# A change to a kernel

A Trainium2 kernel in Tile for eight cores. Each change is traced through the code before it is run; then its result is given, and at the end why.

## The inputs

From the reference program:

~~~python
D_MODEL = 1024
BATCH = 1
SEQ = 512
DEPTH = 1
CHUNK = 64
ATT_HEADS = 8
ATT_KV_HEADS = 2
HEAD_DIM = 64
WINDOW = 128
WIN_CHUNKS = WINDOW // CHUNK
ATT_WIDTH = ATT_HEADS * HEAD_DIM
KV_WIDTH = ATT_KV_HEADS * HEAD_DIM
SSD_INNER = D_MODEL
SSD_HEAD_DIM = 64
SSD_HEADS = SSD_INNER // SSD_HEAD_DIM
SSD_GROUPS = 2
SSD_STATE = 64
CONV_WIDTH = 4
SSD_CONV_DIM = SSD_INNER + 2 * SSD_GROUPS * SSD_STATE
DT_MIN = 0.001
DT_MAX = 0.1
N_EXPERT_GROUPS = 4
EXPERTS_PER_GROUP = 8
N_EXPERTS = N_EXPERT_GROUPS * EXPERTS_PER_GROUP
TOP_K_INNER = 2
D_FF_EXPERT = 256
PLE_DIM = 256
LN_EPS = 1e-5
RMS_EPS = 1e-5
DN_ALPHA = (2 * DEPTH) ** 0.25
DN_BETA = (8 * DEPTH) ** -0.25
NEG_INF = -1e30
IN_PROJ_DIM = ATT_WIDTH + 2 * KV_WIDTH + SSD_INNER + SSD_CONV_DIM + SSD_HEADS + 2 * D_MODEL
kernel_name = 'hybrid_swa_ssd_hmoe_deepnorm'
~~~

The reference program's inputs, by name, type and shape, before any split over the cores:

~~~text
x: bfloat16 [1, 512, 1024]
p: bfloat16 [1, 1, 512, 256]
ln0_w: bfloat16 [1024]
ln0_b: bfloat16 [1024]
w_in: bfloat16 [1, 1024, 5136]
b_gate: bfloat16 [1, 2, 1024]
conv_w: bfloat16 [1, 4, 1280]
conv_b: bfloat16 [1, 1280]
dt_bias: bfloat16 [1, 16]
a_log: bfloat16 [1, 16]
d_skip: bfloat16 [1, 16]
ssd_norm_w: bfloat16 [1, 1024]
sinks: bfloat16 [1, 8]
w_out_attn: bfloat16 [1, 512, 1024]
w_out_ssd: bfloat16 [1, 1024, 1024]
w_out: bfloat16 [1, 1024, 1024]
ln1_w: bfloat16 [1, 1024]
ln1_b: bfloat16 [1, 1024]
w_router_group: bfloat16 [1, 1024, 4]
b_router_group: bfloat16 [1, 4]
w_router_expert: bfloat16 [1, 1024, 32]
b_router_expert: bfloat16 [1, 32]
w_exp_gate: bfloat16 [1, 4, 8, 1024, 256]
w_exp_up: bfloat16 [1, 4, 8, 1024, 256]
w_exp_down: bfloat16 [1, 4, 8, 256, 1024]
w_ple: bfloat16 [1, 256, 1024]
w_ple_gate: bfloat16 [1, 1024, 1024]
b_ple_gate: bfloat16 [1, 1024]
ln2_w: bfloat16 [1, 1024]
ln2_b: bfloat16 [1, 1024]
~~~

## The kernel

This version passes the check below. Parts that the changes do not touch are left out, as marked.

~~~python
import numpy as np
import ml_dtypes
from concourse import mybir
import concourse.bass as bass
BF = mybir.dt.bfloat16
F32 = mybir.dt.float32
AF = mybir.ActivationFunctionType
OP = mybir.AluOpType
AX = mybir.AxisListType
C8 = ("core_a", "core_b", "hbm")
GROUPS = [list(range(8))]
ALPHA = 2.0 ** 0.25
NEG = -1e30
CAP = 64
def input_shard_spec():
    exp = (None, ("core_a", "core_b"), "hbm", None, None)
    return {
        "p": (None, None, C8, None),
        "b_gate": (None, None, C8),
        "dt_bias": (None, C8),
        "a_log": (None, C8),
        "d_skip": (None, C8),
        "sinks": (None, C8),
        "w_exp_gate": exp,
        "w_exp_up": exp,
        "w_exp_down": exp,
    }
def _consts():
    i = np.arange(128)
    ident = np.eye(128, dtype=np.float32)
    ustrict = (i[:, None] < i[None, :]).astype(np.float32)
    uincl = (i[:, None] <= i[None, :]).astype(np.float32)
    ones = np.ones((128, 384), np.float32)
    iota = np.broadcast_to(np.arange(CAP, dtype=np.float32), (128, CAP))
# ... lines 35 to 50 left out
def kernel(tc, ins, outs):
    E = mybir.EngineType
    with tc.manual_schedule(engines={E.Activation, E.PE, E.DVE, E.SP}):
        _body(tc, ins, outs)
def _body(tc, ins, outs):
# ... lines 56 to 62 left out
    wpool_cm = tc.tile_pool(name="w", bufs=1)
    p1_cm = tc.tile_pool(name="ps1", bufs=1, space=bass.MemoryType.PSUM)
    pp_cm = tc.tile_pool(name="ps", bufs=7, space=bass.MemoryType.PSUM)
    with wpool_cm as W, pp_cm as PP, p1_cm as P1:
        def ps(name, shape=(128, 512), dt=F32):
            return PP.tile(list(shape), dt, tag="ps", name=name)
        def ps1(name, shape=(128, 512), dt=F32):
            return P1.tile(list(shape), dt, tag="ps1", name=name)
# ... lines 71 to 74 left out
        def sb(name, shape, dt=BF):
            return W.tile(list(shape), dt, name=name, tag="t_" + share.get(name, name))
        xx = sb("xx", [128, 2, 4, 1024])
        x, xn = xx[:, 0], xx[:, 1]
        xv = ins["x"][0].rearrange("(b p) d -> p b d", p=128)
# ... lines 80 to 110 left out
        ident, uincl, ones_b = (cb[:, 128 * j:128 * (j + 1)] for j in range(3))
        ux = cb[:, 128:640]
        maskneg, ustr = cb[:, 640:768], cb[:, 768:896]
        iota = cb[:, 896:896 + CAP]
        sel = cb[:, 896 + CAP:896 + CAP + 256].rearrange("p (b t) -> p b t", b=4)
        identf, swapf = (cf[:, 128 * j:128 * (j + 1)] for j in range(2))
# ... lines 117 to 133 left out
        def big(out, in_, depth=3, after=None):
            i = nc.sync.dma_start(out=out, in_=in_)
            for j in ([flight[-depth]] if len(flight) >= depth else []) + ([after] if after is not None else []):
                tc.add_manual_dep(i.ins, j.ins.name, mybir.DependencyInfo(mybir.DependencyClass.Sync, mybir.DependencyReason.DATA), reason="bounded prefetch")
            flight.append(i)
# ... lines 139 to 151 left out
        xo = sb("xo", [128, 512])
# ... lines 153 to 161 left out
        wrb = sb("wrb", [128, 8, 36])
        gd(out=wrb[:, :, 0:4], in_=ins["w_router_group"][0].rearrange("(k p) c -> p k c", p=128))
        gd(out=wrb[:, :, 4:36], in_=ins["w_router_expert"][0].rearrange("(k p) c -> p k c", p=128))
        rb = sb("rb", [1, 36])
# ... lines 166 to 172 left out
        po = sb("po", [64, 256])
        gd(out=po[:], in_=ins["p"][0, 0])
        cn = sb("cn", [128, 8], F32)
# ... lines 176 to 179 left out
        xp = sb("xp", [128, 2, 516])
        nc.vector.memset(xp[:, :, 0:3], 0.0)
        def warm(name, n):
            pw_ = ps1("warm" + name)
            for _ in range(n):
                nc.tensor.matmul(pw_[:], one5[:, 0:128], one5[:], start=True, stop=True)
        def rstd_act(var_ap, out_ap, scale=1.0):
            nc.scalar.activation(out_ap, var_ap, AF.Ln, scale=scale, bias=cn[0:out_ap.shape[0], 0:1])
            nc.scalar.activation(out_ap, out_ap, AF.Exp, scale=-0.5)
# ... lines 189 to 193 left out
        vf = sb("vf", [128, 56], F32)
        def stats0(b):
            for c in range(2):
                nc.vector.bn_stats(st0[:, b, c, :], x[:, b, 512 * c:512 * c + 512])
            nc.vector.bn_aggr(mv0[:, b, :], st0[:, b].rearrange("p a c -> p (a c)"))
        warm("0", 8)
        pT = [ps("pT%d" % u, [128, 2, 512], BF) for u in range(4)]
        pva = ps1("pva", [128, 50], BF)
        def norm0(b):
            nc.vector.tensor_scalar(xn[:, b, :], x[:, b, :], mv0[:, b, 0:1], rs0[:, b:b + 1], OP.subtract, OP.mult)
        def trans0(b):
            for k in range(8):
                nc.tensor.transpose(pT[k // 2][:, k % 2, 128 * b:128 * b + 128], xn[:, b, 128 * k:128 * k + 128], ident)
# ... lines 207 to 215 left out
        stats0(3)
        nc.vector.tensor_copy(vf[:, 0:16], pva[:, 0:16])
        rstd_act(mv0[:, 3, 1:2], rs0[:, 3:4])
        nc.vector.tensor_scalar(mv0[:, 2, :], sa0[:], 1.0 / 1024, None, OP.mult)
# ... lines 220 to 227 left out
        trans0(2)
        for k in range(8):
            src = pT[k // 2][:, k % 2, :]
            if k in (0, 3, 6):
                nc.scalar.activation(hT[:, k, :], src, AF.Identity, scale=vf[:, k:k + 1], bias=vf[:, 8 + k:9 + k])
            else:
                nc.vector.tensor_scalar(hT[:, k, :], src, vf[:, k:k + 1], vf[:, 8 + k:9 + k], OP.mult, OP.add)
        nc.tensor.transpose(pva[:, 16:50], vr[:], ident[0:34, 0:34])
        nc.vector.tensor_copy(vf[:, 16:50], pva[:, 16:50])
        psr = ps1("psr", [128, 7])
        nc.tensor.matmul(psr[:], ones_b[0:1, :], srow[:, 0:7], start=True, stop=True)
        sv = sb("sv", [128, 8], F32)
        nc.vector.tensor_copy(sv[:, 0:2], psr[:, 0:2])
# ... lines 241 to 243 left out
        nc.vector.tensor_copy(sv[:, 6:7], psr[:, 6:7])
        def proj(name, w):
            pt = ps(name)
            for k in range(8):
                nc.tensor.matmul(pt[:], w[:, k, :], hT[:, k, :], start=(k == 0), stop=(k == 7))
            return pt
        pvd = ps("pvd", [128, 4, 66])
        for b in range(4):
            for k in range(8):
# ... lines 253 to 262 left out
        nc.scalar.activation(d2[:], d1[:], AF.Abs)
        nc.scalar.activation(d3[:], d2[:], AF.Exp, scale=-1.0)
        nc.scalar.activation(d2[:], d3[:], AF.Ln, bias=1.0)
        nc.scalar.preload_act_table_set("exp_and_others")
# ... lines 267 to 269 left out
        nc.vector.scalar_tensor_tensor(dtt[:], d1[:], 0.0, d2[:], OP.max, OP.add)
        nc.vector.scalar_tensor_tensor(dA[:], dtt[:], -1.0, sv[:, 2:4].unsqueeze(1).to_broadcast([128, 4, 2]), OP.mult, OP.mult)
        nc.vector.tensor_copy(dAb[:, 0], dA[:])
        nc.vector.tensor_tensor(dAb[:, 1], dA[:], dAb[:, 0], OP.subtract)
        qT = sb("qT", [64, 512])
        kT = sb("kT", [64, 512])
        nc.scalar.activation(qT[:], pqk[0:64, :], AF.Copy)
        nc.vector.tensor_copy(kT[:], pqk[64:128, :])
        px = proj("px", wx)
        nc.scalar.activation(xp[:, 0, 3:515], px[:], AF.Copy)
        pac = ps1("pac", [128, 4, 2])
        for i in range(2):
            nc.tensor.matmul(pac[:], uincl, dAb[:, i], start=(i == 0), stop=False, skip_group_check=True)
        for c in range(3):
            for i in range(2):
                nc.tensor.matmul(pac[:, c + 1:4, :], ones_b, dAb[:, i, c:c + 1, :].to_broadcast([128, 3 - c, 2]), start=False, stop=(c == 2 and i == 1), skip_group_check=True)
        nac = sb("nac", [128, 4, 2], F32)
        nc.vector.tensor_scalar(nac[:], pac[:], -1.0, None, OP.mult)
        prow = [ps("prow0"), ps("prow1")]
        rowm = sb("rowm", [128, 2, 4, 128], F32)
        LL = sb("LL", [128, 2, 1280])
        offs = [0, 512, 896, 1152]
        def prow_mm(h):
            for c in range(4):
                for i in range(2):
                    nc.tensor.matmul(prow[h][:, 128 * c:512], dAb[:, i, c, h:h + 1].to_broadcast([128, 128]), ux[:, 0:512 - 128 * c], start=(c == 0 and i == 0), stop=(c == 3 and i == 1), skip_group_check=True)
        def rowmask(h):
            nc.vector.tensor_tensor(rowm[:, h], prow[h][:].rearrange("p (b l) -> p b l", b=4), maskneg.unsqueeze(1).to_broadcast([128, 4, 128]), OP.add)
        def decay(h):
            for q in range(4):
                if q < 3:
                    nc.scalar.activation(LL[:, h, offs[q] + 128:offs[q] + 512 - 128 * q], prow[h][:, 128 * (q + 1):512], AF.Exp, bias=nac[:, q, h:h + 1])
                nc.scalar.activation(LL[:, h, offs[q]:offs[q] + 128], rowm[:, h, q, :], AF.Exp, bias=nac[:, q, h:h + 1])
        prow_mm(0)
        rowmask(0)
        decay(0)
        sc = sb("sc", [128, 4, 256], F32)
        nc.gpsimd.memset(sc[:, 0, 0:128], NEG)
        psc = [ps("psc0", [128, 2, 256]), ps("psc1", [128, 2, 256])]
        for i in range(4):
            k0 = max(0, 128 * (i - 1))
            c0 = 128 if i == 0 else 0
            nc.tensor.matmul(psc[i // 2][:, i % 2, c0:256], qT[:, 128 * i:128 * i + 128], kT[:, k0:128 * (i + 1)], start=True, stop=True)
        prow_mm(1)
        pbc = proj("pbc", wbc)
        nc.vector.scalar_tensor_tensor(sc[:, 0, 128:256], psc[0][:, 0, 128:256], 0.125, ab[:, 128:256], OP.mult, OP.add)
        nc.vector.scalar_tensor_tensor(sc[:, 1, :], psc[0][:, 1, :], 0.125, ab[:, 0:256], OP.mult, OP.add)
        nc.vector.scalar_tensor_tensor(sc[:, 2:4, :], psc[1][:], 0.125, ab[:, 0:256].unsqueeze(1).to_broadcast([128, 2, 256]), OP.mult, OP.add)
        rowmask(1)
        dg = sb("dg", [128, 2, 4, 128])
        for c in range(2):
            for j in range(4):
                nc.vector.tensor_scalar(dg[:, c, j, :], ident, vf[:, 16 + 4 * c + j:17 + 4 * c + j], None, OP.mult)
        mx = sb("mx", [128, 4], F32)
        nmx = sb("nmx", [128, 4], F32)
        es = sb("es", [128, 4], F32)
        sm = sb("sm", [128, 4], F32)
        nc.vector.tensor_reduce(mx[:], sc[:], AX.X, OP.max)
        nc.vector.tensor_scalar(nmx[:], mx[:], sv[:, 6:7], -1.0, OP.max, OP.mult)
        nc.vector.tensor_copy(xp[:, 1, 3:515], pbc[:])
        hbg = sb("hbg", [128, 2], F32)
        nc.vector.tensor_scalar(hbg[:], vf[:, 24:26], 0.5, None, OP.mult)
        nc.vector.tensor_scalar(dts[:], dtt[:], 0.0625, None, OP.mult)
        ddg = sb("ddg", [128, 128])
        nc.vector.tensor_scalar(ddg[:], ident, sv[:, 4:5], None, OP.mult)
        nc.scalar.activation(es[:], nmx[:], AF.Exp, bias=sv[:, 6:7])
        pe = sb("pe", [128, 4, 256])
        for i in range(4):
            nc.scalar.activation(pe[:, i, :], sc[:, i, :], AF.Exp, bias=nmx[:, i:i + 1], accum_out=sm[:, i:i + 1])
        pair_n = []
        def pair_stats(src, mv):
            st = sb("stp%d" % len(pair_n), [128, 12], F32)
            pair_n.append(1)
            nc.vector.bn_stats(st[:, 0:6], src)
            psw = ps1("psw%d" % len(pair_n), [128, 6])
            nc.tensor.matmul(psw[:], swapf, st[:, 0:6], start=True, stop=True)
            nc.vector.tensor_copy(st[:, 6:12], psw[:])
            nc.vector.bn_aggr(mv, st[:])
        def conv(name, c):
            pt = ps(name)
            for j in range(4):
                nc.tensor.matmul(pt[:], dg[:, c, j, :], xp[:, c, j:j + 512], start=(j == 0), stop=False)
            nc.tensor.matmul(pt[:], cbr[:, 128 * c:128 * c + 128], one5[0:1, :], start=False, stop=True)
            return pt
        pcx = conv("pcx", 0)
        pcb = conv("pcb", 1)
        pz = proj("pz", wz)
        xsT = sb("xsT", [128, 512])
        thx = sb("thx", [128, 512])
        Bt = sb("Bt", [64, 512])
        Ct = sb("Ct", [64, 512])
        thb = sb("thb", [128, 512])
        nc.scalar.activation(thx[:], pcx[:], AF.Tanh, scale=0.5)
        nc.vector.scalar_tensor_tensor(xsT[:], thx[:], 1.0, pcx[:], OP.add, OP.mult)
        nc.scalar.activation(thb[:], pcb[:], AF.Tanh, scale=0.5)
        nc.vector.scalar_tensor_tensor(Bt[:], thb[0:64, :], 1.0, pcb[0:64, :], OP.add, OP.mult)
        nc.vector.scalar_tensor_tensor(Ct[:], thb[64:128, :], 1.0, pcb[64:128, :], OP.add, OP.mult)
        decay(1)
        nc.vector.tensor_tensor(sm[:], sm[:], es[:], OP.add)
        nc.vector.reciprocal(es[:], sm[:])
        for i in range(4):
            nc.vector.tensor_scalar(pe[:, i, :], pe[:, i, :], es[:, i:i + 1], None, OP.mult)
        pxs = ps("pxs", [128, 4, 128], BF)
        for b in range(4):
            nc.tensor.transpose(pxs[:, b, :], xsT[:, 128 * b:128 * b + 128], ident)
        pg = [ps("pg0"), ps("pg1"), ps("pg2", [128, 256])]
        gap = [pg[0][:], pg[1][:, 0:384], pg[2][:], pg[1][:, 384:512]]
        for q in range(4):
            nc.tensor.matmul(gap[q], Bt[:, 128 * q:128 * q + 128], Ct[:, 128 * q:512], start=True, stop=True)
        pT2 = ps("pT2", [128, 8, 128], BF)
        for i in range(4):
            if i > 0:
                nc.tensor.transpose(pT2[:, 2 * i, :], pe[:, i, 0:128], ident)
            nc.tensor.transpose(pT2[:, 2 * i + 1, :], pe[:, i, 128:256], ident)
        xdt = sb("xdt", [128, 4, 2, 64])
        nc.vector.tensor_tensor(xdt[:], pxs[:].rearrange("p b (h e) -> p b h e", h=2), dts[:].unsqueeze(3).to_broadcast([128, 4, 2, 64]), OP.mult)
        MM = sb("MM", [128, 2, 1280])
        Gb = sb("Gb", [128, 1280])
# ... lines 388 to 403 left out
        pgt = [None, None]
        def gate_act(j):
            nc.scalar.activation(s1g[:, :, 64 * j:64 * j + 64], pgt[j][:].rearrange("p (s t) -> p s t", s=8), AF.Tanh, scale=0.5, bias=hbg[:, j:j + 1])
        pgt[0] = proj("pgt0", wg[:, 0])
        py = ps("py")
        nc.tensor.matmul(py[:], ddg[:], xsT[:], start=True, stop=False, skip_group_check=True)
        for q in range(4):
            n = 512 - 128 * q
            for h in range(2):
                nc.tensor.matmul(py[64 * h:64 * h + 64, 128 * q:512], xdt[:, q, h, :], MM[:, h, offs[q]:offs[q] + n], start=False, stop=(q == 3), skip_group_check=True)
        pat = ps("pat")
        for i in range(4):
            if i > 0:
                nc.tensor.matmul(pat[:, 128 * i:128 * i + 128], v[:, i - 1].rearrange("p u d -> p (u d)"), pTs[:, 2 * i, :], start=True, stop=False)
            nc.tensor.matmul(pat[:, 128 * i:128 * i + 128], v[:, i].rearrange("p u d -> p (u d)"), pTs[:, 2 * i + 1, :], start=(i == 0), stop=True)
        nc.vector.tensor_tensor(s1y[:], py[:].rearrange("p (s t) -> p s t", s=8), sz[:].rearrange("p (s t) -> p s t", s=8), OP.mult)
        nc.scalar.activation(s1t[:], pat[:].rearrange("p (s t) -> p s t", s=8), AF.Copy)
        pgt[1] = proj("pgt1", wg[:, 1])
        for j in range(2):
            gate_act(j)
        nc.scalar.preload_act_table_set("natural_log_exp_and_others")
        mvo = sb("mvo", [128, 2], F32)
        rso = sb("rso", [128, 1], F32)
        ho = sb("ho", [128, 512], F32)
        pair_stats(xo[:], mvo[:])
        nc.gpsimd.tensor_scalar(rso[:], mvo[:, 1:2], 1e-5, None, OP.add)
        nc.gpsimd.tensor_tensor(rso[:], rso[:], cn[:, 1:2], OP.pow)
        nc.vector.scalar_tensor_tensor(ho[:], xo[:], mvo[:, 0:1], rows["ln0_w"][:], OP.subtract, OP.mult)
        nc.vector.scalar_tensor_tensor(ho[:], ho[:], rso[:], rows["ln0_b"][:], OP.mult, OP.add)
        nc.gpsimd.tensor_scalar(ho[:], ho[:], ALPHA, None, OP.mult)
        wr = sb("wr", [128, 8, 36], F32)
        wrl = sb("wrl", [128, 8, 36], F32)
        nc.vector.tensor_copy(wr[:], wrb[:])
        nc.vector.tensor_tensor(wrl[:], wr[:], vf[:, 34:42].unsqueeze(2).to_broadcast([128, 8, 36]), OP.mult)
        onef = sb("onef", [128, 64], F32)
        nc.gpsimd.memset(onef[:], 1.0)
        rbf = sb("rbf", [1, 36], F32)
        nc.vector.tensor_copy(rbf[:], rb[:])
        with tc.collective(replica_groups=GROUPS, shared_outs=[r1g[:], r1t[:], r1y[:]], sems=3) as cc:
            e1 = []
            for n, (d_, s_) in enumerate(((r1y, s1y), (r1t, s1t), (r1g, s1g))):
                e1.append(cc.remote_dma_broadcast_einops(d_[:], s_[:], remote_sem=cc.sems[n], rearrange="R p S f -> S p R f"))
            for n, d_ in ((0, r1y), (1, r1t), (2, r1g)):
                cc.wait_inc(cc.sems[n], e1[n], acquire=[d_[:]])
        wpl = sb("wpl", [128, 2, 1024])
        big(wpl[:], ins["w_ple"][0].rearrange("(k p) c -> p k c", p=128), 2)
        weg = sb("weg", [128, 4, 8, 256])
        weu = sb("weu", [128, 4, 8, 256])
        for e in range(4):
            big(weg[:, e], ins["w_exp_gate"][0, 0, e].rearrange("(k p) f -> p k f", p=128), 2)
            big(weu[:, e], ins["w_exp_up"][0, 0, e].rearrange("(k p) f -> p k f", p=128), 2)
        wed = sb("wed", [128, 4, 2, 1024])
        for e in range(4):
            big(wed[:, e], ins["w_exp_down"][0, 0, e].rearrange("(k p) d -> p k d", p=128), 2)
        wpg = sb("wpg", [128, 8, 1024])
        wpv = ins["w_ple_gate"][0].rearrange("(k p) c -> p k c", p=128)
        for j in range(4):
            big(wpg[:, 2 * j:2 * j + 2], wpv[:, 2 * j:2 * j + 2], 2)
        pws = ps1("pws", [64, 2, 36])
        for k in range(8):
            nc.tensor.matmul(pws[:, 0, :], onef[:], wrl[:, k, :], start=(k == 0), stop=(k == 7))
        for k in range(8):
            nc.tensor.matmul(pws[:, 1, :], vf[:, 42 + k:43 + k].to_broadcast([128, 64]), wr[:, k, :], start=(k == 0), stop=False)
        nc.tensor.matmul(pws[:, 1, :], onef[0:1, :], rbf[:], start=False, stop=True)
        wsum = sb("wsum", [64, 2, 36], F32)
        nc.vector.tensor_copy(wsum[:], pws[:])
        pob = sb("pob", [128, 2, 64])
        ppo = ps1("ppo", [128, 2, 64], BF)
        for k in range(2):
            nc.tensor.transpose(ppo[:, k, :], po[:, 128 * k:128 * k + 128], ident[0:64, 0:64])
        nc.vector.tensor_copy(pob[:], ppo[:])
        sq = sb("sq", [128, 8, 64])
        nc.scalar.activation(sq[:], r1y[:], AF.Square)
        yw = sb("yw", [128, 8, 64])
        nc.vector.tensor_tensor(yw[:], r1y[:], vf[:, 26:34].unsqueeze(2).to_broadcast([128, 8, 64]), OP.mult)
        prs = ps("prs", [128, 2, 64])
        for g in range(2):
            for r in range(4):
                nc.tensor.matmul(prs[:, g, :], ones_b, sq[:, 4 * g + r, :], start=(r == 0), stop=(r == 3))
        rsn = sb("rsn", [128, 2, 64], F32)
        rstd_act(prs[:], rsn[:], scale=1.0 / 512)
        att = sb("att", [128, 4, 64])
        rpair = r1t[:].rearrange("p (r u) f -> p r u f", u=2)
        nc.vector.tensor_tensor(att[:], rpair[:, :, 0], rpair[:, :, 1], OP.add)
        yn = sb("yn", [128, 2, 4, 64])
        nc.vector.tensor_tensor(yn[:], yw[:].rearrange("p (g r) t -> p g r t", g=2), rsn[:].unsqueeze(2).to_broadcast([128, 2, 4, 64]), OP.mult)
        pya = ps("pya", [128, 8, 64])
        for j in range(8):
# ... lines 492 to 530 left out
        r2 = sb("r2", [128, 4, 1024])
# ... lines 532 to 535 left out
        with tc.collective(replica_groups=GROUPS, shared_outs=[r2[:], r2m[:], r2w[:]], sems=4) as cc:
            AGP = dict(repeat="R (a b) f -> S (R a) b f", sizes={"b": 4})
            def send_h(c):
                return cc.remote_dma_broadcast_einops(r2[:, :, 512 * c:512 * c + 512], s2[64 * c:64 * c + 64, :], remote_sem=cc.sems[c], **AGP)
            lg = sb("lg", [64, 36], F32)
# ... lines 541 to 568 left out
            cc.wait_inc(cc.sems[2], im, acquire=[r2m[:]])
            cc.wait_inc(cc.sems[0], i0, acquire=[r2[:, :, 0:512]])
            cc.wait_inc(cc.sems[1], i1, acquire=[r2[:, :, 512:1024]])
            cc.wait_inc(cc.sems[3], iw, acquire=[r2w[:]])
        nc.gpsimd.tensor_scalar(h1[:], h1c[:], rs1[:], None, OP.mult)
        nc.gpsimd.tensor_tensor(h1[:], h1[:], rows["ln1_b"][:], OP.add)
        warm("2", 5)
        h1b = sb("h1b", [128, 4, 128])
        phb = ps("phb", [128, 4, 128], BF)
        for k in range(4):
            nc.tensor.transpose(phb[:, k, :], s2[:, 128 * k:128 * k + 128], ident)
        nc.scalar.activation(h1b[:], phb[:], AF.Copy)
        pu = sb("pu", [128, 512])
        ppl = ps1("ppl")
        for k in range(2):
            for c in range(2):
                nc.tensor.matmul(ppl[64 * c:64 * c + 64, :], pob[:, k, :], wpl[:, k, 512 * c:512 * c + 512], start=(k == 0), stop=(k == 1), skip_group_check=True)
        nc.vector.tensor_scalar(pu[:], ppl[:], 0.5, None, OP.mult)
        mk = sb("mk", [128, 4, 4])
        nc.vector.tensor_copy(mk[:], r2m[:, :, bass.ds(pid * 4, 4)])
        ppos = ps("ppos", [128, 4, 4])
        nc.tensor.matmul(ppos[:], ustr, mk[:], start=True, stop=False, skip_group_check=True)
        for c in range(3):
            nc.tensor.matmul(ppos[:, c + 1:4, :], ones_b, mk[:, c:c + 1, :].to_broadcast([128, 3 - c, 4]), start=False, stop=(c == 2), skip_group_check=True)
        far = sb("far", [128, 4, 4], F32)
        nc.vector.tensor_scalar(far[:], mk[:], -1.0, -8192.0, OP.add, OP.mult)
        pos = sb("pos", [128, 4, 4], F32)
        nc.vector.tensor_tensor(pos[:], ppos[:], far[:], OP.add)
        cmh = sb("cmh", [128, 4, 4])
        Pm = sb("Pm", [128, 4, 4, CAP])
        xg = sb("xg", [128, 8, 4 * CAP])
        act = sb("act", [128, 4, 2, CAP])
        PT = sb("PT", [128, 2, 4, 128])
        wsl = sb("wsl", [128, 2], F32)
        ysl = sb("ysl", [128, 2, 1024])
        s3 = sb("s3", [128, 2, 4, 512])
        sgm = sb("sgm", [128, 2, CAP], F32)
        def slots(first):
            pPT = ps("pPT", [128, 8, 128], BF)
            for i in range(2):
                for b in range(4):
                    nc.tensor.transpose(pPT[:, 4 * i + b, :], Pm[:, b, 2 * i:2 * i + 2, :].rearrange("p e c -> p (e c)"), ident)
            nc.vector.tensor_copy(PT[:].rearrange("p i b t -> p (i b) t"), pPT[:])
            if first:
                nc.vector.tensor_copy(cmh[:], r2w[:, :, bass.ds(pid * 4, 4)])
            pw = ps("pw", [128, 2, 4])
            for i in range(2):
                for b in range(4):
                    nc.tensor.matmul(pw[:, i, :], Pm[:, b, 2 * i:2 * i + 2, :].rearrange("p e c -> p (e c)"), cmh[:, b, :], start=(b == 0), stop=(b == 3))
            for i in range(2):
                for j in range(2):
                    nc.vector.tensor_scalar(wsl[64 * j:64 * j + 64, i:i + 1], pw[64 * j:64 * j + 64, i, 2 * i + j:2 * i + j + 1], 0.5, None, OP.mult)
        def moe_pass(first):
            for b in range(4):
                nc.vector.tensor_tensor(Pm[:, b], iota.unsqueeze(1).to_broadcast([128, 4, CAP]), pos[:, b, :].unsqueeze(2).to_broadcast([128, 4, CAP]), OP.is_equal)
            for k in range(0, 8, 2):
                pt = ps("pgx%d" % k, [128, 2, 4 * CAP])
                for kk in range(2):
                    for b in range(4):
                        nc.tensor.matmul(pt[:, kk, :], r2[:, b, 128 * (k + kk):128 * (k + kk) + 128], Pm[:, b].rearrange("p e c -> p (e c)"), start=(b == 0), stop=(b == 3))
                if k % 4 == 0:
                    nc.scalar.activation(xg[:, k:k + 2, :], pt[:], AF.Copy)
                else:
                    nc.vector.tensor_copy(xg[:, k:k + 2, :], pt[:])
            for e in range(4):
                pgu = ps("pgu%d" % e, [128, 4, CAP])
                for t, w in ((0, weg), (1, weu)):
                    for f in range(2):
                        for k in range(8):
                            nc.tensor.matmul(pgu[:, 2 * t + f, :], w[:, e, k, 128 * f:128 * f + 128], xg[:, k, CAP * e:CAP * e + CAP], start=(k == 0), stop=(k == 7))
                nc.scalar.activation(sgm[:], pgu[:, 0:2, :], AF.Tanh, scale=0.5)
                nc.vector.scalar_tensor_tensor(sgm[:], sgm[:], 1.0, pgu[:, 0:2, :], OP.add, OP.mult)
                nc.vector.tensor_tensor(act[:, e], sgm[:], pgu[:, 2:4, :], OP.mult)
                if e == 1:
                    slots(first)
            for c in range(2):
                for i in range(2):
                    pd = ps("pd%d%d" % (i, c))
                    for j in range(2):
                        e = 2 * i + j
                        for f in range(2):
                            nc.tensor.matmul(pd[64 * j:64 * j + 64, :], act[:, e, f, :], wed[:, e, f, 512 * c:512 * c + 512], start=(f == 0), stop=(f == 1), skip_group_check=True)
                    if i == 0:
                        nc.scalar.activation(ysl[:, i, 512 * c:512 * c + 512], pd[:], AF.Copy, scale=wsl[:, i:i + 1])
                    else:
                        nc.vector.tensor_scalar(ysl[:, i, 512 * c:512 * c + 512], pd[:], wsl[:, i:i + 1], None, OP.mult)
            for c in range(2):
                for b in range(4):
                    po_ = ps("po%d%d" % (b, c))
                    for i in range(2):
                        nc.tensor.matmul(po_[:], PT[:, i, b, :], ysl[:, i, 512 * c:512 * c + 512], start=(i == 0), stop=(i == 1))
                    dst = s3[:, c, b, :]
                    if not first:
                        nc.vector.tensor_tensor(dst, dst, po_[:], OP.add)
                    elif b % 2 == 0:
                        nc.scalar.activation(dst, po_[:], AF.Copy)
                    else:
                        nc.vector.tensor_copy(dst, po_[:])
        pct = ps("pct", [128, 4])
        for b in range(4):
            nc.tensor.matmul(pct[:], ones_b, mk[:, b, :], start=(b == 0), stop=(b == 3))
        cmax = sb("cmax", [128, 1], F32)
        cint = sb("cint", [128, 1], mybir.dt.int32)
        nc.vector.tensor_reduce(cmax[:], pct[:], AX.X, OP.max)
        nc.vector.tensor_copy(cint[:], cmax[:])
        moe_pass(True)
        cnt = nc.values_load(cint[0:1, 0:1], min_val=0, max_val=512)
        with tc.If(cnt > CAP):
            with tc.For_i(0, (cnt + (CAP - 1)) // CAP - 1, 1):
                nc.vector.tensor_scalar(pos[:], pos[:], -float(CAP), None, OP.add)
                moe_pass(False)
        h2 = sb("h2", [128, 512], F32)
        sg = sb("sg", [128, 512], F32)
        pgl = ps1("pgl")
        for k in range(8):
            for c in range(2):
                nc.tensor.matmul(pgl[64 * c:64 * c + 64, :], h1b[:, k % 4, 64 * (k // 4):64 * (k // 4) + 64], wpg[:, k, 512 * c:512 * c + 512], start=(k == 0), stop=False, skip_group_check=True)
        for c in range(2):
            nc.tensor.matmul(pgl[64 * c:64 * c + 64, :], ones_b[0:1, 0:64], brow[:, 512 * c:512 * c + 512], start=False, stop=True, skip_group_check=True)
        nc.scalar.activation(sg[:], pgl[:], AF.Tanh, scale=0.5)
        nc.scalar.preload_act_table_set("natural_log_exp_and_others")
        nc.vector.scalar_tensor_tensor(sg[:], sg[:], 1.0, pu[:], OP.add, OP.mult)
        nc.vector.scalar_tensor_tensor(h2[:], h1[:], ALPHA, sg[:], OP.mult, OP.add)
        r3 = sb("r3", [128, 2, 4, 512])
        with tc.collective(replica_groups=GROUPS, shared_outs=[r3[:]], sems=2) as cc:
            incs = [cc.remote_dma_broadcast_einops(r3[:, c], s3[:, c], remote_sem=cc.sems[c], rearrange="R (S a) b f -> S (R a) b f", sizes={"a": 16}) for c in range(2)]
            for c in range(2):
# ... lines 696 to 717 left out
~~~

## The check

Each version is built for the chip and then run in the instruction-level simulator with its race detector on. The run must end, and the outputs must be finite and agree with the reference within bounds. A version can fail by a data race, a semaphore race, a deadlock, NaN or inf, wrong values, a read of memory that it has not written, or a refusal by the build. The simulator fills memory that was never written with NaN and refuses most reads of bytes that still belong to an earlier tile. Tile gives a tile its slot at its first write; tiles of one tag take their slots in the order in which the code first writes them, while other ready work may be reordered; a deadlock over slots is found when the kernel is built.

## Change 1, to the kernel above

~~~diff
--- before.py
+++ after.py
@@ -12,6 +12,7 @@
 ALPHA = 2.0 ** 0.25
 NEG = -1e30
 CAP = 64
+CAP2 = 32
 def input_shard_spec():
     exp = (None, ("core_a", "core_b"), "hbm", None, None)
     return {
@@ -228,12 +229,14 @@
         trans0(2)
         for k in range(8):
             src = pT[k // 2][:, k % 2, :]
-            if k in (0, 3, 6):
+            if k in (0, 1, 6):
                 nc.scalar.activation(hT[:, k, :], src, AF.Identity, scale=vf[:, k:k + 1], bias=vf[:, 8 + k:9 + k])
             else:
                 nc.vector.tensor_scalar(hT[:, k, :], src, vf[:, k:k + 1], vf[:, 8 + k:9 + k], OP.mult, OP.add)
         nc.tensor.transpose(pva[:, 16:50], vr[:], ident[0:34, 0:34])
         nc.vector.tensor_copy(vf[:, 16:50], pva[:, 16:50])
+        vfb = sb("vfb", [128, 16])
+        nc.vector.tensor_copy(vfb[:], pva[:, 34:50])
         psr = ps1("psr", [128, 7])
         nc.tensor.matmul(psr[:], ones_b[0:1, :], srow[:, 0:7], start=True, stop=True)
         sv = sb("sv", [128, 8], F32)
@@ -275,6 +278,10 @@
         kT = sb("kT", [64, 512])
         nc.scalar.activation(qT[:], pqk[0:64, :], AF.Copy)
         nc.vector.tensor_copy(kT[:], pqk[64:128, :])
+        dg = sb("dg", [128, 2, 4, 128])
+        for c in range(2):
+            for j in range(4):
+                nc.vector.tensor_scalar(dg[:, c, j, :], ident, vf[:, 16 + 4 * c + j:17 + 4 * c + j], None, OP.mult)
         px = proj("px", wx)
         nc.scalar.activation(xp[:, 0, 3:515], px[:], AF.Copy)
         pac = ps1("pac", [128, 4, 2])
@@ -300,6 +307,20 @@
                 if q < 3:
                     nc.scalar.activation(LL[:, h, offs[q] + 128:offs[q] + 512 - 128 * q], prow[h][:, 128 * (q + 1):512], AF.Exp, bias=nac[:, q, h:h + 1])
                 nc.scalar.activation(LL[:, h, offs[q]:offs[q] + 128], rowm[:, h, q, :], AF.Exp, bias=nac[:, q, h:h + 1])
+        pair_n = []
+        def pair_stats(src, mv, between=None):
+            st = sb("stp%d" % len(pair_n), [128, 12], F32)
+            pair_n.append(1)
+            nc.vector.bn_stats(st[:, 0:6], src)
+            if between is not None:
+                between()
+            psw = ps1("psw%d" % len(pair_n), [128, 6])
+            nc.tensor.matmul(psw[:], swapf, st[:, 0:6], start=True, stop=True)
+            nc.vector.tensor_copy(st[:, 6:12], psw[:])
+            nc.vector.bn_aggr(mv, st[:])
+        mvo = sb("mvo", [128, 2], F32)
+        rso = sb("rso", [128, 1], F32)
+        ho = sb("ho", [128, 512], F32)
         prow_mm(0)
         rowmask(0)
         decay(0)
@@ -316,35 +337,26 @@
         nc.vector.scalar_tensor_tensor(sc[:, 1, :], psc[0][:, 1, :], 0.125, ab[:, 0:256], OP.mult, OP.add)
         nc.vector.scalar_tensor_tensor(sc[:, 2:4, :], psc[1][:], 0.125, ab[:, 0:256].unsqueeze(1).to_broadcast([128, 2, 256]), OP.mult, OP.add)
         rowmask(1)
-        dg = sb("dg", [128, 2, 4, 128])
-        for c in range(2):
-            for j in range(4):
-                nc.vector.tensor_scalar(dg[:, c, j, :], ident, vf[:, 16 + 4 * c + j:17 + 4 * c + j], None, OP.mult)
+        nc.vector.tensor_copy(xp[:, 1, 3:515], pbc[:])
+        pair_stats(xo[:], mvo[:])
+        nc.gpsimd.tensor_scalar(rso[:], mvo[:, 1:2], 1e-5, None, OP.add)
+        nc.gpsimd.tensor_tensor(rso[:], rso[:], cn[:, 1:2], OP.pow)
         mx = sb("mx", [128, 4], F32)
         nmx = sb("nmx", [128, 4], F32)
         es = sb("es", [128, 4], F32)
         sm = sb("sm", [128, 4], F32)
         nc.vector.tensor_reduce(mx[:], sc[:], AX.X, OP.max)
         nc.vector.tensor_scalar(nmx[:], mx[:], sv[:, 6:7], -1.0, OP.max, OP.mult)
-        nc.vector.tensor_copy(xp[:, 1, 3:515], pbc[:])
         hbg = sb("hbg", [128, 2], F32)
         nc.vector.tensor_scalar(hbg[:], vf[:, 24:26], 0.5, None, OP.mult)
         nc.vector.tensor_scalar(dts[:], dtt[:], 0.0625, None, OP.mult)
         ddg = sb("ddg", [128, 128])
         nc.vector.tensor_scalar(ddg[:], ident, sv[:, 4:5], None, OP.mult)
+        decay(1)
         nc.scalar.activation(es[:], nmx[:], AF.Exp, bias=sv[:, 6:7])
         pe = sb("pe", [128, 4, 256])
         for i in range(4):
             nc.scalar.activation(pe[:, i, :], sc[:, i, :], AF.Exp, bias=nmx[:, i:i + 1], accum_out=sm[:, i:i + 1])
-        pair_n = []
-        def pair_stats(src, mv):
-            st = sb("stp%d" % len(pair_n), [128, 12], F32)
-            pair_n.append(1)
-            nc.vector.bn_stats(st[:, 0:6], src)
-            psw = ps1("psw%d" % len(pair_n), [128, 6])
-            nc.tensor.matmul(psw[:], swapf, st[:, 0:6], start=True, stop=True)
-            nc.vector.tensor_copy(st[:, 6:12], psw[:])
-            nc.vector.bn_aggr(mv, st[:])
         def conv(name, c):
             pt = ps(name)
             for j in range(4):
@@ -352,6 +364,12 @@
             nc.tensor.matmul(pt[:], cbr[:, 128 * c:128 * c + 128], one5[0:1, :], start=False, stop=True)
             return pt
         pcx = conv("pcx", 0)
+        pws = ps1("pws", [64, 2, 36])
+        for j in range(2):
+            for k in range(8):
+                nc.tensor.matmul(pws[:, j, :], vfb[:, 8 * j + k:8 * j + k + 1].to_broadcast([128, 64]), wrb[:, k, :], start=(k == 0), stop=(j == 0 and k == 7))
+        nc.tensor.matmul(pws[:, 1, :], ones_b[0:1, 0:64], rb[:], start=False, stop=True)
+        wsum = sb("wsum", [64, 2, 36], F32)
         pcb = conv("pcb", 1)
         pz = proj("pz", wz)
         xsT = sb("xsT", [128, 512])
@@ -364,11 +382,11 @@
         nc.scalar.activation(thb[:], pcb[:], AF.Tanh, scale=0.5)
         nc.vector.scalar_tensor_tensor(Bt[:], thb[0:64, :], 1.0, pcb[0:64, :], OP.add, OP.mult)
         nc.vector.scalar_tensor_tensor(Ct[:], thb[64:128, :], 1.0, pcb[64:128, :], OP.add, OP.mult)
-        decay(1)
         nc.vector.tensor_tensor(sm[:], sm[:], es[:], OP.add)
         nc.vector.reciprocal(es[:], sm[:])
         for i in range(4):
             nc.vector.tensor_scalar(pe[:, i, :], pe[:, i, :], es[:, i:i + 1], None, OP.mult)
+        nc.vector.tensor_copy(wsum[:], pws[:])
         pxs = ps("pxs", [128, 4, 128], BF)
         for b in range(4):
             nc.tensor.transpose(pxs[:, b, :], xsT[:, 128 * b:128 * b + 128], ident)
@@ -422,23 +440,16 @@
         for j in range(2):
             gate_act(j)
         nc.scalar.preload_act_table_set("natural_log_exp_and_others")
-        mvo = sb("mvo", [128, 2], F32)
-        rso = sb("rso", [128, 1], F32)
-        ho = sb("ho", [128, 512], F32)
-        pair_stats(xo[:], mvo[:])
-        nc.gpsimd.tensor_scalar(rso[:], mvo[:, 1:2], 1e-5, None, OP.add)
-        nc.gpsimd.tensor_tensor(rso[:], rso[:], cn[:, 1:2], OP.pow)
+        pob = sb("pob", [128, 2, 64])
+        ppo = ps1("ppo", [128, 2, 64], BF)
+        for k in range(2):
+            nc.tensor.transpose(ppo[:, k, :], po[:, 128 * k:128 * k + 128], ident[0:64, 0:64])
+        nc.vector.tensor_copy(pob[:], ppo[:])
         nc.vector.scalar_tensor_tensor(ho[:], xo[:], mvo[:, 0:1], rows["ln0_w"][:], OP.subtract, OP.mult)
         nc.vector.scalar_tensor_tensor(ho[:], ho[:], rso[:], rows["ln0_b"][:], OP.mult, OP.add)
         nc.gpsimd.tensor_scalar(ho[:], ho[:], ALPHA, None, OP.mult)
-        wr = sb("wr", [128, 8, 36], F32)
         wrl = sb("wrl", [128, 8, 36], F32)
-        nc.vector.tensor_copy(wr[:], wrb[:])
-        nc.vector.tensor_tensor(wrl[:], wr[:], vf[:, 34:42].unsqueeze(2).to_broadcast([128, 8, 36]), OP.mult)
-        onef = sb("onef", [128, 64], F32)
-        nc.gpsimd.memset(onef[:], 1.0)
-        rbf = sb("rbf", [1, 36], F32)
-        nc.vector.tensor_copy(rbf[:], rb[:])
+        nc.vector.tensor_tensor(wrl[:], wrb[:], vf[:, 34:42].unsqueeze(2).to_broadcast([128, 8, 36]), OP.mult)
         with tc.collective(replica_groups=GROUPS, shared_outs=[r1g[:], r1t[:], r1y[:]], sems=3) as cc:
             e1 = []
             for n, (d_, s_) in enumerate(((r1y, s1y), (r1t, s1t), (r1g, s1g))):
@@ -459,19 +470,12 @@
         wpv = ins["w_ple_gate"][0].rearrange("(k p) c -> p k c", p=128)
         for j in range(4):
             big(wpg[:, 2 * j:2 * j + 2], wpv[:, 2 * j:2 * j + 2], 2)
-        pws = ps1("pws", [64, 2, 36])
-        for k in range(8):
-            nc.tensor.matmul(pws[:, 0, :], onef[:], wrl[:, k, :], start=(k == 0), stop=(k == 7))
-        for k in range(8):
-            nc.tensor.matmul(pws[:, 1, :], vf[:, 42 + k:43 + k].to_broadcast([128, 64]), wr[:, k, :], start=(k == 0), stop=False)
-        nc.tensor.matmul(pws[:, 1, :], onef[0:1, :], rbf[:], start=False, stop=True)
-        wsum = sb("wsum", [64, 2, 36], F32)
-        nc.vector.tensor_copy(wsum[:], pws[:])
-        pob = sb("pob", [128, 2, 64])
-        ppo = ps1("ppo", [128, 2, 64], BF)
+        pu = sb("pu", [128, 512])
+        ppl = ps1("ppl")
         for k in range(2):
-            nc.tensor.transpose(ppo[:, k, :], po[:, 128 * k:128 * k + 128], ident[0:64, 0:64])
-        nc.vector.tensor_copy(pob[:], ppo[:])
+            for c in range(2):
+                nc.tensor.matmul(ppl[64 * c:64 * c + 64, :], pob[:, k, :], wpl[:, k, 512 * c:512 * c + 512], start=(k == 0), stop=(k == 1), skip_group_check=True)
+        nc.vector.tensor_scalar(pu[:], ppl[:], 0.5, None, OP.mult)
         sq = sb("sq", [128, 8, 64])
         nc.scalar.activation(sq[:], r1y[:], AF.Square)
         yw = sb("yw", [128, 8, 64])
@@ -572,18 +576,13 @@
             cc.wait_inc(cc.sems[3], iw, acquire=[r2w[:]])
         nc.gpsimd.tensor_scalar(h1[:], h1c[:], rs1[:], None, OP.mult)
         nc.gpsimd.tensor_tensor(h1[:], h1[:], rows["ln1_b"][:], OP.add)
-        warm("2", 5)
+        warm("2", 7)
         h1b = sb("h1b", [128, 4, 128])
         phb = ps("phb", [128, 4, 128], BF)
         for k in range(4):
             nc.tensor.transpose(phb[:, k, :], s2[:, 128 * k:128 * k + 128], ident)
         nc.scalar.activation(h1b[:], phb[:], AF.Copy)
-        pu = sb("pu", [128, 512])
-        ppl = ps1("ppl")
-        for k in range(2):
-            for c in range(2):
-                nc.tensor.matmul(ppl[64 * c:64 * c + 64, :], pob[:, k, :], wpl[:, k, 512 * c:512 * c + 512], start=(k == 0), stop=(k == 1), skip_group_check=True)
-        nc.vector.tensor_scalar(pu[:], ppl[:], 0.5, None, OP.mult)
+        warm("3", 4)
         mk = sb("mk", [128, 4, 4])
         nc.vector.tensor_copy(mk[:], r2m[:, :, bass.ds(pid * 4, 4)])
         ppos = ps("ppos", [128, 4, 4])
@@ -603,51 +602,57 @@
         ysl = sb("ysl", [128, 2, 1024])
         s3 = sb("s3", [128, 2, 4, 512])
         sgm = sb("sgm", [128, 2, CAP], F32)
-        def slots(first):
-            pPT = ps("pPT", [128, 8, 128], BF)
-            for i in range(2):
+        def moe_pass(first, cap):
+            n, per = 4 * cap // 128, 128 // cap
+            flat = lambda t, k: t[:].rearrange(k)
+            Pv = flat(Pm, "p b e c -> p (b e c)")[:, 0:16 * cap].rearrange("p (b e c) -> p b e c", b=4, e=4)
+            Pf = flat(Pm, "p b e c -> p (b e c)")[:, 0:16 * cap].rearrange("p (b s) -> p b s", b=4)
+            xv = flat(xg, "p k s -> p (k s)")[:, 0:32 * cap].rearrange("p (k s) -> p k s", k=8)
+            av = flat(act, "p e f c -> p (e f c)")[:, 0:8 * cap].rearrange("p (e f c) -> p e f c", e=4, f=2)
+            for b in range(4):
+                nc.vector.tensor_tensor(Pv[:, b], iota[:, 0:cap].unsqueeze(1).to_broadcast([128, 4, cap]), pos[:, b, :].unsqueeze(2).to_broadcast([128, 4, cap]), OP.is_equal)
+            for k in range(0, 8, 2):
+                pt = ps("pgx%d" % k, [128, 2, 4 * cap])
+                for kk in range(2):
+                    for b in range(4):
+                        nc.tensor.matmul(pt[:, kk, :], r2[:, b, 128 * (k + kk):128 * (k + kk) + 128], Pf[:, b], start=(b == 0), stop=(b == 3))
+                if k % 4 == 0:
+                    nc.scalar.activation(xv[:, k:k + 2, :], pt[:], AF.Copy)
+                else:
+                    nc.vector.tensor_copy(xv[:, k:k + 2, :], pt[:])
+            pPT = ps("pPT", [128, 4 * n, 128], BF)
+            for i in range(n):
                 for b in range(4):
-                    nc.tensor.transpose(pPT[:, 4 * i + b, :], Pm[:, b, 2 * i:2 * i + 2, :].rearrange("p e c -> p (e c)"), ident)
-            nc.vector.tensor_copy(PT[:].rearrange("p i b t -> p (i b) t"), pPT[:])
+                    nc.tensor.transpose(pPT[:, 4 * i + b, :], Pf[:, b, 128 * i:128 * i + 128], ident)
             if first:
                 nc.vector.tensor_copy(cmh[:], r2w[:, :, bass.ds(pid * 4, 4)])
-            pw = ps("pw", [128, 2, 4])
-            for i in range(2):
-                for b in range(4):
-                    nc.tensor.matmul(pw[:, i, :], Pm[:, b, 2 * i:2 * i + 2, :].rearrange("p e c -> p (e c)"), cmh[:, b, :], start=(b == 0), stop=(b == 3))
-            for i in range(2):
-                for j in range(2):
-                    nc.vector.tensor_scalar(wsl[64 * j:64 * j + 64, i:i + 1], pw[64 * j:64 * j + 64, i, 2 * i + j:2 * i + j + 1], 0.5, None, OP.mult)
-        def moe_pass(first):
-            for b in range(4):
-                nc.vector.tensor_tensor(Pm[:, b], iota.unsqueeze(1).to_broadcast([128, 4, CAP]), pos[:, b, :].unsqueeze(2).to_broadcast([128, 4, CAP]), OP.is_equal)
-            for k in range(0, 8, 2):
-                pt = ps("pgx%d" % k, [128, 2, 4 * CAP])
-                for kk in range(2):
-                    for b in range(4):
-                        nc.tensor.matmul(pt[:, kk, :], r2[:, b, 128 * (k + kk):128 * (k + kk) + 128], Pm[:, b].rearrange("p e c -> p (e c)"), start=(b == 0), stop=(b == 3))
-                if k % 4 == 0:
-                    nc.scalar.activation(xg[:, k:k + 2, :], pt[:], AF.Copy)
-                else:
-                    nc.vector.tensor_copy(xg[:, k:k + 2, :], pt[:])
+            nc.vector.tensor_copy(PT[:, 0:n].rearrange("p i b t -> p (i b) t"), pPT[:])
             for e in range(4):
-                pgu = ps("pgu%d" % e, [128, 4, CAP])
+                pgu = ps("pgu%d" % e, [128, 4, cap])
                 for t, w in ((0, weg), (1, weu)):
                     for f in range(2):
                         for k in range(8):
-                            nc.tensor.matmul(pgu[:, 2 * t + f, :], w[:, e, k, 128 * f:128 * f + 128], xg[:, k, CAP * e:CAP * e + CAP], start=(k == 0), stop=(k == 7))
-                nc.scalar.activation(sgm[:], pgu[:, 0:2, :], AF.Tanh, scale=0.5)
-                nc.vector.scalar_tensor_tensor(sgm[:], sgm[:], 1.0, pgu[:, 0:2, :], OP.add, OP.mult)
-                nc.vector.tensor_tensor(act[:, e], sgm[:], pgu[:, 2:4, :], OP.mult)
+                            nc.tensor.matmul(pgu[:, 2 * t + f, :], w[:, e, k, 128 * f:128 * f + 128], xv[:, k, cap * e:cap * e + cap], start=(k == 0), stop=(k == 7))
+                nc.scalar.activation(sgm[:, :, 0:cap], pgu[:, 0:2, :], AF.Tanh, scale=0.5)
+                nc.vector.scalar_tensor_tensor(sgm[:, :, 0:cap], sgm[:, :, 0:cap], 1.0, pgu[:, 0:2, :], OP.add, OP.mult)
+                nc.vector.tensor_tensor(av[:, e], sgm[:, :, 0:cap], pgu[:, 2:4, :], OP.mult)
+                if e == 0:
+                    pw = ps("pw", [128, n, 4])
+                    for i in range(n):
+                        for b in range(4):
+                            nc.tensor.matmul(pw[:, i, :], Pf[:, b, 128 * i:128 * i + 128], cmh[:, b, :], start=(b == 0), stop=(b == 3))
                 if e == 1:
-                    slots(first)
-            for c in range(2):
-                for i in range(2):
+                    for i in range(n):
+                        for j in range(per):
+                            js = slice(cap * j, cap * j + cap)
+                            nc.vector.tensor_scalar(wsl[js, i:i + 1], pw[js, i, per * i + j:per * i + j + 1], 0.5, None, OP.mult)
+            for c in range(2):
+                for i in range(n):
                     pd = ps("pd%d%d" % (i, c))
-                    for j in range(2):
-                        e = 2 * i + j
+                    for j in range(per):
+                        e = per * i + j
                         for f in range(2):
-                            nc.tensor.matmul(pd[64 * j:64 * j + 64, :], act[:, e, f, :], wed[:, e, f, 512 * c:512 * c + 512], start=(f == 0), stop=(f == 1), skip_group_check=True)
+                            nc.tensor.matmul(pd[cap * j:cap * j + cap, :], av[:, e, f, :], wed[:, e, f, 512 * c:512 * c + 512], start=(f == 0), stop=(f == 1), skip_group_check=True)
                     if i == 0:
                         nc.scalar.activation(ysl[:, i, 512 * c:512 * c + 512], pd[:], AF.Copy, scale=wsl[:, i:i + 1])
                     else:
@@ -655,8 +660,8 @@
             for c in range(2):
                 for b in range(4):
                     po_ = ps("po%d%d" % (b, c))
-                    for i in range(2):
-                        nc.tensor.matmul(po_[:], PT[:, i, b, :], ysl[:, i, 512 * c:512 * c + 512], start=(i == 0), stop=(i == 1))
+                    for i in range(n):
+                        nc.tensor.matmul(po_[:], PT[:, i, b, :], ysl[:, i, 512 * c:512 * c + 512], start=(i == 0), stop=(i == n - 1))
                     dst = s3[:, c, b, :]
                     if not first:
                         nc.vector.tensor_tensor(dst, dst, po_[:], OP.add)
@@ -671,12 +676,13 @@
         cint = sb("cint", [128, 1], mybir.dt.int32)
         nc.vector.tensor_reduce(cmax[:], pct[:], AX.X, OP.max)
         nc.vector.tensor_copy(cint[:], cmax[:])
-        moe_pass(True)
+        moe_pass(True, CAP)
         cnt = nc.values_load(cint[0:1, 0:1], min_val=0, max_val=512)
         with tc.If(cnt > CAP):
-            with tc.For_i(0, (cnt + (CAP - 1)) // CAP - 1, 1):
-                nc.vector.tensor_scalar(pos[:], pos[:], -float(CAP), None, OP.add)
-                moe_pass(False)
+            nc.vector.tensor_scalar(pos[:], pos[:], -float(CAP - CAP2), None, OP.add)
+            with tc.For_i(0, (cnt - CAP + (CAP2 - 1)) // CAP2, 1):
+                nc.vector.tensor_scalar(pos[:], pos[:], -float(CAP2), None, OP.add)
+                moe_pass(False, CAP2)
         h2 = sb("h2", [128, 512], F32)
         sg = sb("sg", [128, 512], F32)
         pgl = ps1("pgl")
~~~

### Trace

**Step 1. Hunks in order.**
- `CAP2 = 32` is added.
- The `hT` evacuation moves k=1 to ScalarE and k=3 to VectorE.
- New `vfb` [128,16] bf16 is copied from `pva[:, 34:50]`.
- `dg` moves ahead of `px`.
- `pair_stats`, `mvo`, `rso`, `ho` are declared earlier. The `xo` statistics run after the `pbc` copy, using `psw1` on tag ps1.
- `decay(1)` moves before the `es` exponential.
- `pws` and `wsum` move to the conv stage with bf16 operands. `wr`, `onef`, `rbf` go.
- `ppo`/`pob` move before collective 1, and `ppl`/`pu` before `sq`.
- Warm counts change, and `warm("3", 4)` is added.
- `moe_pass(first, cap)` absorbs `slots`, with flattened views. The overflow loop uses cap 32.

**Step 2. Evacuation and `vfb`.** k=0 and k=1 now both read bank `pT[0]` on ScalarE. k=2 and k=3 read `pT[1]` on VectorE. k=6 (ScalarE) and k=7 (VectorE) still share `pT[3]`, a cross-engine pair that Tile orders by bank. Every k still writes its own `hT[:, k, :]`. `vfb` reads columns 34 to 49, written by `nc.tensor.transpose(pva[:, 16:50], ...)` just above. `psr` takes the ps1 slot after that copy. Closed.

**Step 3. `dg` and `decay(1)`.** `dg` reads `vf[:, 16:24]`, filled by `tensor_copy(vf[:, 16:50], ...)`, and `ident`, so its values are unchanged. `decay(1)` needs `prow[1]` (`prow_mm(1)`), `rowm[:, 1]` (`rowmask(1)`) and `nac`, all issued earlier. It writes the second half of `LL`, whose slot `decay(0)` already opened. ScalarE now frees `prow1` sooner, which does not tighten the seven-slot ring.

**Step 4. Does the earlier `psw1` close a cycle?** ps1 has one slot. Its order here is `pac`, `psw1`, `pws`. `pac` is released by the `nac` copy on VectorE, well before. VectorE issues the score operations, `rowmask(1)`, the `pbc` copy and then `bn_stats`. PE has already issued the score products, `prow_mm(1)` and `pbc`. It then runs `psw[:], swapf, st[:, 0:6]`, and VectorE copies the result. Each wait points to an earlier instruction. `rso` on GpSimd reads `mvo` in SBUF and `cn`, with no PSUM operand. Its second instruction reads the first one's output, on the same partitions and under Tile's semaphores. `between` is None.

**Step 5. `pws`.** PE issues `pcx`, then for j=0, k=0..7: `vfb[:, k:k+1]` broadcast to [128,64] against `wrb[:, k, :]` [128,36], giving 64×36. For j=1, k=0 `start=True` clears the bank's bits, but group 0 is complete and its data stays. k=1..7 add, then `ones_b[0:1, 0:64]` with `rb` [1,36] adds the bias and stops. `vfb[:, 8+k]` equals `vf[:, 42+k]`, so the second group has the right vector. Both operands of every matmul are bf16.
Is precision lost? `pva` is a bf16 tile, so `vfb` holds the same numbers as `vf`. The old `wr` and `rbf` were float copies of the bf16 `wrb` and `rb`. Products accumulate in fp32, so only rounding order can differ. `wrl` now multiplies `wrb` directly into F32, a legal mixed-type VectorE operation.

**Step 6. Holding `pws` until `wsum`.** The copy follows the `pe` scaling on VectorE. That VectorE stretch needs `pcx`, `pcb`, the Tanh results and `sm`. PE reaches `pcb` without another printed ps1 tile. `pcx` has a slot because older ring tiles were read by earlier instructions. The lines after `Gb` are left out, but they follow `wsum` in program order. No cycle is visible.

**Step 7. `ppo`, `ppl`.** `pob` is written before collective 1. `wpl` is loaded by `big(wpl[:], ...)` before the `ppl` products. c=0 covers partitions 0-63 and c=1 covers 64-127, so their starts clear different quadrants. `ppl` is read into `pu`, and the next ps1 tile follows. The `share` map is left out, so tag collisions of the moved `dg`, `ho`, `pob`, `pu` cannot be tested. Later use of `wr`, `onef` or `rbf` in omitted lines also cannot be seen. `warm("3", 4)` writes its own ps1 tile and has no reader.

**Step 8. First pass, cap 64.** n=2, per=2. `Pv` covers 1024 elements, `xv` 2048 and `av` 512, all exactly the tile sizes. `pgx` is 2×256×4 = 2048 bytes. `pPT` is 8×128×2 = 2048 bytes, one bank. `cmh` is written before PE uses it in `pw` at e=0, and `r2w` was acquired in the collective. VectorE then copies `pPT`, evacuates e=0 and e=1, and reads `pw`. PE between needs only `pgu1` and later tiles. The ring has seven slots, so `pw` staying live blocks nothing.

**Step 9. Overflow pass, cap 32.** n=1, per=4. `Pf` is [128,4,128], `xv` uses 1024 elements and `av` 256. `pgx` writes 256 floats. `pd` receives j=0..3 at partitions 0, 32, 64, 96, M=32. Each start clears only its own quadrant. Is base 96 legal? The Trainium skill's tensor-engine page gives 0/32/64/96 as column positions and states that the output's start partition is the column tile. `wsl[96:128]` reads `pw[96:128, 0, 3:4]`, expert 3, matching row 32·3+c. For i=0 ScalarE writes all of `ysl[:, 0]`. `PT[:, 0:1]` is fully written, and `start`, `stop` both hold at i=0 = n-1.

**Step 10. Counts.** After pass one `pos` loses 32, then 32 at each trip. The first trip sees positions 64-95 as 0-31 and the next 96-127. cnt=65 gives (1+31)//32 = 1 trip, cnt=96 gives 1, cnt=97 gives 2, and cnt=512 gives 14, whose last trip covers 480-511. Unselected rows start above 8192 and lose at most 480, so they never match iota. Could the bound be negative? Execution is inside `tc.If(cnt > CAP)`, so the value is at least 1. How the builder ranges the expression is not printed.

**Step 11. Neighbours and space.** Removed copies and the memset had no printed reader beyond `wrl` and `pws`, both rewritten. Storage shrinks by `wr` (1152 bytes per partition), `onef` and `rbf`, against 32 bytes for `vfb`.

**Step 12. Forecast.** No printed line gives a certain fault. The riskiest new access is the four-way `pd[cap * j:cap * j + cap, :]`, closed by its quadrant-aligned bases and separate start regions. Residual doubt lies in hidden tag sharing for the moved tiles and in the builder's treatment of the loop bound. A pass is expected.

Verdict before the run: it passes the check (chance of passing: 76 in 100).

### Result

The version passed the check.

## Why change 1 passed

A near version deadlocked:

~~~text
concourse.bass_interp.DeadlockException: Deadlock detected!
Tile ppo_645 (needed by I-646, InstMatmult from kernel.py::445) is waiting for a slot of tag 'ps1' of pool 'ps1' (bufs=1); all of that tag's slots are held by pws_509.
If the tiles on a line above must be live at the same time, raise bufs= for their tag or give some of them another tag.
Core 0, ins I-647, InstMatmult from kernel.py::445 deadlocked waiting for instruction I-646, InstMatmult from kernel.py::445 to start in instruction I-647
Core 0, ins I-648, InstTensorCopy from kernel.py::446 deadlocked waiting for instruction I-647, InstMatmult from kernel.py::445 to complete in instruction I-648
[cut]
~~~

From that version to this one:

~~~diff
--- before.py
+++ after.py
@@ -387,4 +387,5 @@
         for i in range(4):
             nc.vector.tensor_scalar(pe[:, i, :], pe[:, i, :], es[:, i:i + 1], None, OP.mult)
+        nc.vector.tensor_copy(wsum[:], pws[:])
         pxs = ps("pxs", [128, 4, 128], BF)
         for b in range(4):
@@ -450,5 +451,4 @@
         wrl = sb("wrl", [128, 8, 36], F32)
         nc.vector.tensor_tensor(wrl[:], wrb[:], vf[:, 34:42].unsqueeze(2).to_broadcast([128, 8, 36]), OP.mult)
-        nc.vector.tensor_copy(wsum[:], pws[:])
         with tc.collective(replica_groups=GROUPS, shared_outs=[r1g[:], r1t[:], r1y[:]], sems=3) as cc:
             e1 = []
~~~

`P1` has `bufs=1`, so each tile of tag `ps1` can take the slot only after the previous tile's last access, which for `pws` is its last reader. Here `pws` is followed by `ppo`. What keeps this safe is `nc.vector.tensor_copy(wsum[:], pws[:])`, placed after the `pe` scaling. It comes before `nc.vector.tensor_copy(pob[:], ppo[:])` on VectorE, and its inputs do not depend on `ppo`.

In the near version that copy followed the `wrl` multiply, so VectorE reached it only after the `pob` copy. The `pob` copy needs the `ppo` transposes, the transposes need the slot, and the slot needs the `wsum` copy. The message states the middle of this: `ppo_645` waits for tag `ps1`, held by `pws_509`. I-648, an `InstTensorCopy`, waits for I-647; it is likely the `pob` copy.

The ordering comes from the code, since `manual_schedule` lists DVE and PE. The bufs=1 slot rule comes from the code and the message. The Trainium skill also calls VectorE a strict FIFO. Tile found the cycle while building, so that version gave no program for a chip.

The trace in hindsight. The forecast was right. Step 6 came closest: it placed `wsum` before the omitted lines and asked what holding `pws` blocks. Neither it nor step 7 paired `ppo` with the `wsum` copy, the pairing that the near run shows to be decisive; step 12 named `pd` as the riskiest access instead.

Step 10 is false in "Unselected rows start above 8192". `far` is exactly 8192 for them and `ppos` can be 0, so they start at or above 8192. After losing 480 they stay at 7712 or more, and the conclusion holds.

The pass settles the doubts about tag sharing and about the builder accepting the loop bound. Steps 6, 7 and 11 leaned on left-out lines. Whether the check's data entered the overflow loop is not shown.

To carry over. When a PSUM tile of a bufs=1 tag is moved earlier, check that its last read neither follows, on its own in-order engine, an instruction that waits for the next tile of that tag, nor depends on such an instruction.
